# A change to a kernel

A Trainium2 kernel in raw Bass. Each change is traced through the code before it is run; then its result is given, and at the end why.

## The inputs

From the reference program:

~~~python
D_MODEL = 1024
BATCH = 1
SEQ = 256
DEPTH = 2
N_MIXERS = 4
HEAD_DIM = 64
N_HEADS = D_MODEL // HEAD_DIM
ROT_DIM = HEAD_DIM // 4
ROPE_THETA = 500000.0
Q_BLOCK = 128
DIL_CONFIGS = ((128, 1), (512, 4), (2048, 16))
N_HEADS_DIL = 8
DIL_GROUP_WIDTH = N_HEADS_DIL * HEAD_DIM
DIL_IN_WIDTH = len(DIL_CONFIGS) * 3 * DIL_GROUP_WIDTH
IDX_HEADS = 8
IDX_DIM = 64
TOPK_TOKENS = 256
DSA_IN_WIDTH = 3 * D_MODEL + IDX_HEADS * IDX_DIM + IDX_DIM + IDX_HEADS
MOBA_BLOCK = 256
MOBA_TOPK = 3
MOBA_Q_CHUNK = 32
D_FF = 4 * D_MODEL
PLE_DIM = 256
EPS = 1e-6
GRID_W = 64
CTX_LEN = 256
ROPE_THETA_2 = 10000.0
N_MOD = 6
MLA_HEADS = 8
MLA_NOPE = 64
MLA_ROPE = 32
MLA_V = 64
MLA_Q_RANK = 384
MLA_KV_RANK = 256
POOL_WINDOWS = (2, 4, 8, 16)
POOL_WIDTH = 512
POOL_GROUP = POOL_WIDTH // len(POOL_WINDOWS)
MIX0_IN = MLA_Q_RANK + MLA_KV_RANK + MLA_ROPE + POOL_WIDTH
MIX0_OUT = MLA_HEADS * MLA_V + POOL_WIDTH
GQA_HEADS = 8
GQA_KV_HEADS = 2
GQA_HEAD_DIM = 128
D_FF_2 = 2816
CONV_W = 3
def setup_inputs(seed=0):
    out = dict(first_inputs(seed))
    for name, value in second_inputs(seed + 1).items():
        if name != "x":
            out[name + "_2"] = value
    return out
def setup_inputs(seed=0):
    import zlib
    import numpy as np
    out = dict(_drawn_inputs(seed))
    spreads = {}
    factors = {'g_ple': 7.303,
     'ctx_2': 2.94,
     'b_mod_2': 2.848,
     'mla_g_q_2': 8.0,
     'mla_g_kv_2': 8.0,
     'pool_scale_2': 6.97,
     'gqa_g_q_2': 8.0,
     'gqa_g_k_2': 8.0,
     'ffn_conv_b_2': 8.0}
    for name, (base, spread) in spreads.items():
        noise = np.random.default_rng([zlib.crc32(name.encode()), seed]).standard_normal(out[name].shape)
        drawn = base * np.exp(spread * noise) if base else spread * noise
        out[name] = __import__('jax').numpy.asarray(drawn.astype(out[name].dtype))
    for name, factor in factors.items():
        out[name] = (out[name] * factor).astype(out[name].dtype)
    return out
~~~

## The kernel

This version passes the check below. Parts that the changes do not touch are left out, as marked.

~~~python
from contextlib import ExitStack
import concourse.bass as bass
import numpy as np
from concourse import mybir
F32 = mybir.dt.float32
F32R = mybir.dt.float32r
I32 = mybir.dt.int32
ALU = mybir.AluOpType
ACT = mybir.ActivationFunctionType
AX = mybir.AxisListType
P = 128
D = 1024
S = 256
# ... lines 14 to 19 left out
HEADS, HD = 16, 64
# ... lines 21 to 27 left out
SLOT = 2048
RAW = 3
SPLIT = 3
# ... lines 31 to 74 left out
        self.noted, self.seen, self.count, self.engine, self.sems = noted, {}, {}, {}, {}
        self.last = {}
    def raised(self, engine, family, key=None, by=1):
# ... lines 78 to 80 left out
        self.last[engine] = (family, self.count[family])
# ... lines 82 to 86 left out
    def after(self, family, key=None):
        return self.noted[family, key] if self.noted else 1
    def after_phase(self, engine, i):
        last = self.noted["end", (engine, i)] if self.noted else None
# ... lines 91 to 95 left out
def build(nc, A, out, noted, dry_stop=None):
    C = Counting(noted)
    with ExitStack() as ctx:
# ... lines 99 to 110 left out
        whi = sb("whi", [P, SPLIT, SLOT], F32R)
        wlo = sb("wlo", [P, SPLIT, SLOT], F32R)
# ... lines 113 to 116 left out
        uh, ul = u2[:, 0, :, :], u2[:, 1, :, :]
# ... lines 118 to 133 left out
        small = sb("small", [P, 64])
        ident, ones, negtri, negones, perm1, perm_m, perm_g, past = (squares[:, j, :] for j in range(8))
        ps = ctx.enter_context(nc.psum_tensor("ps", [P, 8, 512], F32))
# ... lines 137 to 140 left out
        K = 1024
# ... lines 142 to 147 left out
        k1 = arena("k1", [P, 8, S], 8 * K)
# ... lines 149 to 155 left out
        v2 = arena("v2", [P, 2, 3 * 512], 24 * K)
# ... lines 157 to 199 left out
        phases = []
        def linear(name, W, nk, cols, T, kind, mode="T", m=P, xin=("u", 0), kmax=8, tok0=0, k0=0, split=True, last=None):
            job = dict(kind="linear", name=name, evac=kind, T=T, mode=mode, m=m, x=xin, tok0=tok0, groups=[])
            for g, (c0, nc_) in enumerate(cols):
                grp = []
                nparts = -(-nk // kmax)
                sizes = [nk // nparts + (1 if i < nk % nparts else 0) for i in range(nparts)]
                a = 0
                for kn in sizes:
                    ck = dict(job=job, g=g, k=a, kn=kn, C=nc_, src=W[(k0 + a) * P:(k0 + a + kn) * P, c0:c0 + nc_],
                              r=len(chunks), first=a == 0, last=a + kn == nk)
                    assert kn * nc_ <= SLOT
                    chunks.append(ck)
                    grp.append(ck)
                    a += kn
                job["groups"].append(grp)
            phases.append(job)
            return job
# ... lines 218 to 222 left out
        for l in range(2):
# ... lines 224 to 226 left out
            else:
                phase("scale", pre=("g_mix_pre", l))
            if l == 0:
                Wi = A["w_in_sb"][0]
                linear("stick_qk", Wi, 8, pairs(0, 2 * D), S, "qk1")
                linear("stick_v", Wi, 8, pairs(2 * D, D, 512), S, "v", mode="V", kmax=4)
                phase("stick")
                linear("stick_out", A["w_out_sb"][0], 8, pairs(0, D), S, "y")
            else:
# ... lines 236 to 242 stand in the diff
            phase("join", gain=("g_mix_post", l), pre=("g_ffn_pre", l))
            linear(f"ff_in{l}", A["w_ff_in"][l], 8, pairs(0, DFF), S, "relu2")
            linear(f"ff_out{l}", A["w_ff_out"][l], 32, pairs(0, D), S, "y", xin=("h", 0))
            phases[-1].update(stat="y")
            phase("join", gain=("g_ffn_post", l), pre=("g_ple", l))
            linear(f"ple{l}", A["w_ple"][l], 2, [(0, D)], S, "ple", xin=("p", 0))
            linear(f"gate{l}", A["w_ple_gate"][l], 8, pairs(0, D), S, "gate")
        for l in range(2):
# ... lines 251 to 255 left out
            if l == 0:
                Wi = A["mix0_w_in_2"][0]
                linear("mix_p", Wi, 8, pairs(672, 512), T2, "mixp")
                linear("mix_c", Wi, 8, [(0, 256), (256, 256), (512, 160)], T2, "mixc")
# ... lines 260 to 262 left out
                linear("uv", A["mla_w_uv_2"][0], 2, pairs(0, 512), T2, "v", mode="V", xin=("c", 3))
                linear("pool_w", A["pool_w_2"][0].rearrange("g i o -> (g i) o"), 4, [(0, P)], T2, "poolw", xin=("u", 0))
                phase("softmax", what="mla")
                linear("mix_out", A["mix0_w_out_2"][0], 8, pairs(0, D), T2, "gated", last=(0, 2))
                phases[-1].update(mod=(0, 2), stat="h")
            else:
                Wi = A["gqa_w_in_2"][0]
                linear("gqa_k", Wi, 8, pairs(D, 256), T2, "kg")
                linear("gqa_q", Wi, 8, pairs(0, D), S, "qg")
                linear("gqa_v", Wi, 8, pairs(D + 256, 256), T2, "v", mode="V")
                phase("softmax", what="gqa")
# ... lines 274 to 278 left out
            for n, (f0, nf) in enumerate(halves):
# ... lines 280 to 283 left out
                linear(f"down{l}{n}", Wd, nf, pairs(0, D), Tt, only, xin=("h", 0), k0=f0)
# ... lines 285 to 298 left out
        for r, c in enumerate(chunks):
            c["r"] = c["s"] = r
        mla_i = max((i for i, p in enumerate(phases) if p.get("what") == "mla"), default=None)
        def jobs_at(name):
# ... lines 303 to 308 stand in the diff
            sets.append(dict(i=len(sets), l=a // 12, c0=a % 12, c1=a % 12 + b - a, vecs=(0, 1) if b - a == 2 else (0,)))
        share = dict(stick_qk=1, stick_v=2, stick_out=1, ff_out0=2, dil_qk0=1, dil_v0=1, dil_qk1=1, dil_v1=1,
                     dil_qk2=1, ff_out1=2, up00=4, down00=4, up01=4, down01=4)
        mod_steps, mod_place, mod_dma, mod_tiles = {}, {}, {}, []
        todo = [(st, c, k) for st in sets for c in range(st["c0"], st["c1"], 2) for k in range(KD)]
        free_at, early = 1, 0
        for ck in chunks:
            r, job = ck["r"], ck["job"]
            room = share.get(job["name"], 0)
            if job.get("stat") and ck["g"] + 1 == len(job["groups"]):
# ... lines 319 to 343 left out
        for p in phases:
            before = phases[p["i"] - 1] if p["i"] else None
            p["barrier"] = p["kind"] not in ("join", "scale", "entry", "cnorm") and p["i"] != 1
# ... lines 347 to 383 left out
        gi = 0
# ... lines 385 to 400 left out
        for p in phases:
            if p["kind"] == "linear":
                for g in p["groups"]:
                    group_sem[g[0]["gi"]] = "group_read_v" if p["evac"] in VREADS else "group_read_s"
                if p.get("stat") == "y":
                    group_sem[p["groups"][-1][0]["gi"]] = "group_read_s"
# ... lines 407 to 483 left out
        def softmax_units(what):
            units = []
            if what == "dil":
                for pair in range(4):
                    for q in range(2):
                        for hd in (2 * pair, 2 * pair + 1):
# ... lines 490 to 496 left out
                            units.append(dict(prod=prod, W=3 * nk * P, mask=(0 if q == 0 else 384), vals=vals,
                                              scale=HD ** -0.5, rows=(o, o + 64), pair=pair, q=q, opair=pair, col=q * P))
# ... lines 499 to 512 left out
            if what == "gqa":
                for hd in range(8):
                    for q in range(2):
# ... lines 516 to 518 left out
                        units.append(dict(prod=prod, W=T2, mask=None, vals=vals, scale=P ** -0.5, rows=(0, P),
                                          pair=hd, opair=hd, q=q, col=q * P))
# ... lines 521 to 546 left out
        def at(family, key=None):
            return C.sems[family], C.after(family, key)
# ... lines 549 to 596 left out
        def _(pe):
            def up(family, key=None):
                return C.sems[family], C.raised("tensor", family, key)
            def mm(out_, lhsT, rhs, start, stop):
                return pe.matmul(out_, lhsT, rhs, start=start, stop=stop, skip_group_check=True)
# ... lines 602 to 627 left out
                    pe.wait_ge(*at(group_sem[c["gi"] - 2], ("group", c["gi"] - 2)))
# ... lines 629 to 646 left out
            def swap_pending():
                while pending:
                    q, g = pending.pop()
                    tile, perm, _, _, r = rotation(q, g)
                    pe.wait_ge(*at("group_read_s", ("group", q["groups"][g][0]["gi"])))
# ... lines 652 to 666 left out
            def linear_pe(p):
                T = p["T"]
                idle(p.get("idle", 0))
                for g, grp in enumerate(p["groups"]):
                    for c in grp:
                        if p["evac"] == "gate" and c["first"] and g < 2:
                            pe.wait_ge(*at("moved", ("ple", p["i"] - 1, (c["gi"] % 2) * 2 + 1)))
                        elif c["first"] and c["gi"] >= 2:
                            pe.wait_ge(*at(group_sem[c["gi"] - 2], ("group", c["gi"] - 2)))
                        pe.wait_ge(*at("weights_low", c["s"]))
                        s = c["s"] % SPLIT
                        A_ = acc(c, T)
                        if p["mode"] == "T":
# ... lines 680 to 687 left out
                            for (j, c0, m), k in steps:
# ... lines 689 to 703 left out
                                if tail(p, g) and j == 0 and en:
                                    last.then_inc(*up("first_tile", p["i"]))
# ... lines 706 to 725 left out
                        last.then_inc(*up("weights_used", c["s"]))
# ... lines 727 to 771 left out
            def ple_pe(p, half):
                c = p["groups"][0][0]
                if half == 1:
                    pe.wait_ge(*at("weights_low", c["s"]))
                    pe.wait_ge(*at("operand_low", p["fed"](0)))
                before = 2 if half == 0 else 1
                pe.wait_ge(*at(group_sem[c["gi"] - before], ("group", c["gi"] - before)))
                s = c["s"] % SPLIT
                for g in embedding_banks(p)[2 * half:2 * half + 2]:
# ... lines 781 to 789 left out
                    last.then_inc(*(up("ple_done", (p["i"], g)) if g != embedding_banks(p)[1] else up("weights_used", c["s"])))
            def pool_pe(p):
                c = p["groups"][0][0]
                pe.wait_ge(*at("weights_low", c["s"]))
                pe.wait_ge(*at("rotated", swaps[0] - 1))
                pe.wait_ge(*at("rstd_ready", (latent_i, "kv")))
                s = c["s"] % SPLIT
                pe.wait_ge(*at("operand_low", (latent_i, "pool")))
                for g in range(4):
                    w = [b[:, s, g * P:(g + 1) * P] for b in (whi, wlo)]
                    o = ps[:, 4 + g, :]
                    mm(o, w[0], uh[:, g, :], True, False)
                    mm(o, w[0], ul[:, g, :], False, False)
                    last = mm(o, w[1], uh[:, g, :], False, True)
                last.then_inc(*up("weights_used", c["s"]))
# ... lines 805 to 824 left out
                for k in (2 * q, 2 * q + 1):
                    for t in range(2):
                        last = pe.transpose(ps[:, 4 + q, (k % 2) * S + t * P:(k % 2) * S + (t + 1) * P], xin[:, 2 + t, k * P:(k + 1) * P], ident)
                last.then_inc(*up("turned", ("ctx", q)))
# ... lines 829 to 835 stand in the diff
                kind, i = p["kind"], p["i"]
                if kind not in ("linear", "cnorm"):
                    swap_pending()
                if kind in ("stick", "softmax"):
                    last_linear(i)
                elif kind not in ("apply", "join", "scale", "entry", "cnorm"):
# ... lines 842 to 866 left out
                        mm(ps[:, 4, 0:p["T"]], ones, sq[:, k % 2, 0:p["T"]], k == 0, k == p["n"] - 1).then_inc(
                            *up("stat_summed", (i, k)))
                elif kind == "linear":
                    if p["evac"] == "poolw":
# ... lines 871 to 877 stand in the diff
                        for hd in (2 * j, 2 * j + 1):
                            if hd >= 6:
                                pe.wait_ge(*at("stick_weights", (i, hd - 6)))
                        for keys in range(2):
                            for hd in (2 * j, 2 * j + 1):
                                o, b = (hd % 2) * 64, hd % 6
                                qh = q1[o:o + 64, j, :]
                                if keys == 0:
                                    mm(ps[:, b, 0:256], k1[o:o + 64, j, 0:P], qh, True, False)
                                else:
                                    mm(ps[:, b, 256:384], k1[o:o + 64, j, P:S], qh[:, P:S], False, True).then_inc(*up("scores", (i, hd)))
# ... lines 889 to 917 left out
                elif kind == "softmax":
                    units = softmax_units(p["what"])
                    wide = p["what"] == "dil"
                    bank_w = 384 if wide else 512
                    heads_of = 2 if p["what"] != "gqa" else 1
                    def scores(m):
# ... lines 924 to 930 left out
                        for j, (_, rhs, col) in enumerate(us[0]["prod"]):
                            width = rhs.shape[-1]
                            c0 = 0
                            while c0 < width:
                                w = min(width - c0, bank_w - (col + c0) % bank_w)
                                ends = j + 1 == len(us[0]["prod"]) and c0 + w == width
                                for u in us:
                                    n = u["n"]
                                    lhsT, rhs_, _ = u["prod"][j]
                                    bank = (n % 2) * 2 + (col + c0) // bank_w if wide else n % 4
# ... lines 941 to 954 left out
                    def turn(u):
                        if wide:
# ... lines 957 to 959 left out
                        if p["what"] == "mla" and n < 2:
# ... lines 961 to 966 left out
                        last.then_inc(*up("turned", (i, n)))
                    def attend(m):
                        us = units[m * heads_of:(m + 1) * heads_of]
                        kt = us[0]["W"] // P
# ... lines 971 to 976 stand in the diff
                            for u in us:
                                a, b = u["rows"]
                                o = ps[a:b, 6 + u["pair"] % 2, u["q"] * P:(u["q"] + 1) * P]
# ... lines 980 to 997 stand in the diff
                elif kind in ("final", "dump"):
                    for k in range(8):
                        if kind == "final":
# ... lines 1001 to 1009 left out
        def _(act):
            def up(family, key=None):
                return C.sems[family], C.raised("scalar", family, key)
            def own():
                return C.sems[C.last["scalar"][0]], C.last["scalar"][1]
            def split_high(s):
# ... lines 1016 to 1020 left out
                if s >= SPLIT:
                    act.wait_ge(*at("weights_used", s - SPLIT))
                act.wait_ge(*own())
                nc.scalar.activation(whi[:, s % SPLIT, 0:n], raw[:, c["r"] % RAW, 0:n], ACT.Copy).then_inc(
                    *up("weights_high", s))
            def hidden_high(p, g):
# ... lines 1027 to 1031 left out
                nc.scalar.activation(hh[:, 2 * g * S:2 * (g + 1) * S].rearrange("p (t c) -> p t c", t=2), y[:, 2 * b:2 * b + 2, 0:S], ACT.Copy).then_inc(
                    *up("operand_high", (p["i"], g)))
            def more_rows():
                act.wait_ge(*at("turned", "more_rows"))
                for n, dst in enumerate((convv[:, 0, 0:88], convv[:, 1, 0:88], bmod[:, 0:96])):
                    act.wait_ge(*own())
                    nc.scalar.activation(dst, ps[:, 5, (n + 1) * P:(n + 1) * P + (88, 88, 96)[n]], ACT.Copy).then_inc(*up("scalar_step"))
            def angles_and_conditioning():
# ... lines 1040 to 1046 left out
                nc.scalar.activation(silu[:, 0, :], vec[:, ROW["c_2"]:ROW["c_2"] + 8], ACT.Exp, scale=-1.0).then_inc(
                    *up("scalar_step"))
                act.wait_ge(*own())
                nc.scalar.activation(silu[:, 1, :], vec[:, ROW["c_ctx_2"]:ROW["c_ctx_2"] + 8], ACT.Exp, scale=-1.0).then_inc(
# ... lines 1051 to 1053 left out
            def head_rstd_pending():
                while pending:
# ... lines 1056 to 1060 left out
                    nc.scalar.activation(dst, src, ACT.Ln, scale=1.0 / P, bias=small[:, 40:41]).then_inc(*up("scalar_step"))
                    act.wait_ge(*own())
                    nc.scalar.activation(dst, dst, ACT.Exp, scale=-0.5).then_inc(*up("rstd_ready", ("head", n)))
                    heads[0] += 1
            def hidden_high_conv(p, g):
                for j in range(2):
                    act.wait_ge(*at("group_read_v", (p["i"], g, j)))
                    act.wait_ge(*own())
                    nc.scalar.activation(hid(hh, g - 1 + j, p["T"]), csil[:, j, 0:p["T"]], ACT.Copy).then_inc(
                        *up("operand_high", (p["i"], g, j)))
            def squares_of(p, g):
                T, i = p["T"], p["i"]
                src = y if p["stat"] == "y" else h
                act.wait_ge(*at("group_read_v", ("group", p["groups"][g][0]["gi"])))
# ... lines 1075 to 1086 left out
            def last_tile(p, j):
# ... lines 1088 to 1090 left out
                if p["stat"] == "y":
                    tile = acc(c, S)[:, j, :]
                    act.wait_ge(*(at("weights_used", p["groups"][-1][-1]["s"]) if j else at("first_tile", i)))
# ... lines 1094 to 1096 left out
                    nc.scalar.activation(y[:, 6 + j, 0:S], tile, ACT.Copy, scale=gain(phases[i + 1], 6 + j)).then_inc(
# ... lines 1098 to 1102 left out
            def gains(p, g):
                for k in (2 * g, 2 * g + 1):
                    act.wait_ge(*own())
                    nc.scalar.activation(y[:, k, 0:S], y[:, k, 0:S], ACT.Copy, scale=gain(phases[p["i"] + 1], k)).then_inc(*up("scalar_step"))
            def rstd_of(i, T):
                act.wait_ge(*at("stat_summed", (i, 3)))
                act.wait_ge(*own())
                nc.scalar.activation(lnv[:, 0:T], ps[:, 4, 0:T], ACT.Ln, scale=1.0 / D, bias=small[:, 40:41]).then_inc(
                    *up("scalar_step"))
                act.wait_ge(*own())
                nc.scalar.activation(rstd[:, 0:T], lnv[:, 0:T], ACT.Exp, scale=-0.5).then_inc(
# ... lines 1114 to 1125 left out
            def context_root():
                act.wait_ge(*at("stat_summed", ("ctx", 3)))
                act.wait_ge(*own())
                nc.scalar.activation(rstd[:, S:T2], ps[:, 4, 0:S], ACT.Ln, scale=1.0 / D, bias=small[:, 40:41]).then_inc(*up("scalar_step"))
                act.wait_ge(*own())
                nc.scalar.activation(rstd[:, S:T2], rstd[:, S:T2], ACT.Exp, scale=-0.5).then_inc(*up("rstd_ready", "ctx"))
            def modulated_high(k, s_):
# ... lines 1133 to 1135 left out
                nc.scalar.activation(y[:, k, sl], y[:, k, sl], ACT.Identity, bias=mod_at(0, 0, k, s_), scale=mod_at(0, 1, k, s_)).then_inc(*up("scalar_step"))
                act.wait_ge(*own())
                nc.scalar.activation(uh[:, k, sl], y[:, k, sl], ACT.Copy).then_inc(*up("operand_high", key))
# ... lines 1139 to 1155 left out
            def latent_root(name, n, bank, r):
                act.wait_ge(*at("stat_summed", (latent_i, name)))
                act.wait_ge(*own())
                nc.scalar.activation(lnv[:, :], ps[:, bank, :], ACT.Ln, scale=1.0 / (P * n), bias=small[:, 40:41]).then_inc(*up("scalar_step"))
                act.wait_ge(*own())
                nc.scalar.activation(r, lnv[:, :], ACT.Exp, scale=-0.5).then_inc(*up("rstd_ready", (latent_i, name)))
            def latent_high(k):
                act.wait_ge(*at("normed", (latent_i, k)))
                act.wait_ge(*own())
                nc.scalar.activation(ch[:, k, :], y[:, k, :], ACT.Copy).then_inc(*up("operand_high", (latent_i, k)))
# ... lines 1166 to 1201 left out
            def evac(p, grp):
# ... lines 1203 to 1215 left out
                elif kind == "qk2":
                    grp_no = int(p["name"][-1])
                    act.wait_ge(*own())
                    nc.scalar.activation(qk2[:, grp_no * 8 + g * 2:grp_no * 8 + g * 2 + 2, :], A_, ACT.Copy).then_inc(
                        *up("group_read_s", key))
                elif kind == "v":
# ... lines 1222 to 1229 left out
                    elif name.startswith("dil_v"):
                        c0 = int(name[-1]) * 512 + g * C_
                        for t in range(2):
                            act.wait_ge(*own())
                            nc.scalar.activation(v2[:, t, c0:c0 + C_], src[:, t, :], ACT.Copy, scale=small[:, 48 + t:49 + t]).then_inc(
# ... lines 1235 to 1241 left out
                    nc.scalar.activation(dst, src, ACT.Copy).then_inc(*up("group_read_s", key))
# ... lines 1243 to 1250 left out
                elif kind == "mixc":
                    if g < 2:
                        act.wait_ge(*own())
                        nc.scalar.activation(y[:, 2 * g:2 * g + 2, :], A_, ACT.Copy).then_inc(*up("group_read_s", key))
                    else:
                        act.wait_ge(*own())
                        nc.scalar.activation(y[:, 4, :], A_[:, 0, :], ACT.Copy).then_inc(*up("scalar_step"))
                        act.wait_ge(*own())
                        nc.scalar.activation(kr[0:96, :], A_[0:96, 1, :], ACT.Copy).then_inc(*up("group_read_s", key))
                elif kind == "mixp":
                    for j in range(2):
                        act.wait_ge(*own())
                        nc.scalar.activation(pbuf[:, 2 * g + j, :, PAD:PAD + S], A_[:, j, :].rearrange("p (s c) -> p s c", s=2), ACT.Copy).then_inc(
                            *up("group_read_s", key if j else None))
                elif kind == "uq":
                    act.wait_ge(*own())
                    nc.scalar.activation(qm[0:96, 2 * g:2 * g + 2, :], A_[0:96], ACT.Copy, scale=MLA_HD ** -0.5).then_inc(*up("group_read_s", key))
                elif kind == "uk":
                    for par in range(2):
                        act.wait_ge(*own())
                        nc.scalar.activation(km[0:64, 4 * g + par:4 * g + 4:2, :], A_[64 * par:64 * par + 64], ACT.Copy).then_inc(
                            *up("group_read_s", key if par else None))
                elif kind in ("qg", "kg"):
# ... lines 1274 to 1281 left out
                    nc.scalar.activation(dst, A_, ACT.Copy, scale=vec[:, ROW[gain_]:ROW[gain_] + 1]).then_inc(*up("group_read_s", key))
                elif kind == "poolw":
                    pass
                elif kind == "conv" and g % 2 == 0:
                    l, f0 = p["l"], p["f0"]
                    for j in range(2):
                        f = f0 + g + j
                        act.wait_ge(*own())
                        nc.scalar.activation(cacc[:, j, 0:T], A_[:, j, :], ACT.Identity, bias=convv[:, l, 66 + f:67 + f], scale=convv[:, l, 22 + f:23 + f]).then_inc(
# ... lines 1291 to 1303 left out
            def pool_high(i, t):
                act.wait_ge(*own())
                nc.scalar.activation(uh[:, 4 + t, :], ps[:, 4 + t, :], ACT.Copy, scale=vec[:, ROW["pool_scale_2"] + t:ROW["pool_scale_2"] + t + 1]).then_inc(
                    *up("operand_high", ("pool", t)))
            def context_copied(q):
                act.wait_ge(*at("turned", ("ctx", q)))
                act.wait_ge(*own())
                nc.scalar.activation(h[:, 2 * q:2 * q + 2, S:T2], ps[:, 4 + q, :].rearrange("p (k c) -> p k c", k=2), ACT.Copy).then_inc(
                    *up("turned_copied", ("ctx", q)))
            def mod_rows(r):
# ... lines 1314 to 1318 left out
                nc.scalar.activation(modrow, ps[:, 7, :], ACT.Copy).then_inc(*up("mod_rows", st["i"]))
            nc.scalar.preload_act_table_set("natural_log_exp_and_others")
            for p in phases:
# ... lines 1322 to 1331 left out
                if kind == "init":
# ... lines 1333 to 1343 left out
                    for g in range(4):
# ... lines 1345 to 1347 left out
                        nc.scalar.activation(h[:, 2 * g:2 * g + 2, 0:S], ps[:, 1 + g % 3, :].rearrange("p (k c) -> p k c", k=2), ACT.Copy).then_inc(
                            *up("turned_copied", ("x", g)))
                elif kind == "stats":
# ... lines 1351 to 1368 left out
                    nc.scalar.activation(lnv[:, 0:p["T"]], ps[:, 4, 0:p["T"]], ACT.Ln, scale=1.0 / p["D"], bias=small[:, 40:41]).then_inc(
                        *up("scalar_step"))
                    act.wait_ge(*own())
                    nc.scalar.activation(rstd[:, 0:p["T"]], lnv[:, 0:p["T"]], ACT.Exp, scale=-0.5).then_inc(
                        *up("rstd_ready", i))
                    if i == 1:
                        act.wait_ge(*at("turned", "rows"))
                        act.wait_ge(*own())
                        nc.scalar.activation(vec[:, 0:at_row], ps[:, 0, 0:at_row], ACT.Copy).then_inc(*up("moved", "rows"))
                elif kind == "apply":
                    for k in range(p["n"]):
                        act.wait_ge(*at("normed", (i, k)))
                        dst = ch if p.get("dst") == "c" else uh
                        k_ = p.get("s0", 0) + k if p.get("dst") == "c" else k
                        if "mod" in p:
                            for s_, sl in segs(p["T"]):
# ... lines 1385 to 1389 left out
                                nc.scalar.activation(y[:, k, sl], y[:, k, sl], ACT.Identity, bias=mod_at(l, which, k, s_), scale=mod_at(l, which + 1, k, s_)).then_inc(
                                    *up("scalar_step"))
                        act.wait_ge(*own())
                        nc.scalar.activation(dst[:, k_, 0:p["T"]], y[:, p.get("s0", 0) + k, 0:p["T"]], ACT.Copy).then_inc(
                            *up("operand_high", (i, k)))
                    if i == 2:
                        for s in range(1, SPLIT):
                            split_high(s)
# ... lines 1398 to 1404 stand in the diff
                            nc.scalar.activation(small[:, 48:50], ps[:, 5, 0:2 * P].rearrange("p (t c) -> p t c", t=2)[:, :, 0], ACT.Copy).then_inc(
                                *up("turned_copied", (p["sums"], "root")))
                        if p.get("stat") and grp[0]["g"] >= 1:
                            squares_of(p, grp[0]["g"] - 1)
                            if phases[i + 1]["kind"] == "join":
                                gains(p, grp[0]["g"] - 1)
                        if p["mode"] == "V":
                            head_rstd_pending()
                        for c in grp[:-1]:
                            split_high(c["s"] + SPLIT)
# ... lines 1415 to 1419 left out
                        already = bool(pending) or (p["evac"] == "gate" and grp[-1]["s"] + SPLIT not in early + late)
                        if p["evac"] == "gate" and already:
                            split_high(grp[-1]["s"] + SPLIT)
                        evac(p, grp)
                        if already and p["evac"] != "gate":
                            split_high(grp[-1]["s"] + SPLIT)
# ... lines 1426 to 1433 left out
                        if not already and grp[-1]["s"] + SPLIT not in early + late:
                            split_high(grp[-1]["s"] + SPLIT)
# ... lines 1436 to 1441 left out
                        if p["name"].startswith("ff_out") and grp[0]["g"] == 2:
                            act.wait_ge(*at("turned", (i, "p")))
                            act.wait_ge(*own())
                            nc.scalar.activation(ph_[:, :, :], ps[:, 5, :].rearrange("p (k c) -> p k c", k=2), ACT.Copy).then_inc(
# ... lines 1446 to 1469 left out
                elif kind == "scale":
                    gate = phases[i - 1]
                    act.wait_ge(*at("weights_used", gate["groups"][3][-1]["s"]))
# ... lines 1473 to 1486 left out
                elif kind == "stick":
                    def ex(hd):
# ... lines 1489 to 1493 left out
                        nc.scalar.activation(sbe[:, b, :], sbt[:, b, :], ACT.Exp, scale=-1.0).then_inc(*up("scalar_step"))
# ... lines 1495 to 1499 left out
                    def high(pair):
                        act.wait_ge(*at("attended", (i, 2 * pair + 1)))
                        act.wait_ge(*own())
                        nc.scalar.activation(uh[:, pair, 0:S], ps[:, 6 + pair % 2, 0:S], ACT.Copy).then_inc(
# ... lines 1504 to 1518 left out
                elif kind == "softmax":
                    units = softmax_units(p["what"])
                    N = len(units)
                    def exp_(u):
# ... lines 1523 to 1533 left out
                        nc.scalar.activation(pr[:, n % 4, 0:W], src, ACT.Exp, scale=-1.0 if u["mask"] is not None else 1.0, bias=small[:, b:b + 1], accum_out=small[:, 4 + b:5 + b]).then_inc(
                            *up("weights_exp", (i, n)))
                    def copy_(u):
# ... lines 1537 to 1540 left out
                        if p["what"] == "dil":
                            for half, bank, _ in turn_banks(units, n):
                                act.wait_ge(*at("turned", (i, n, half)))
                                act.wait_ge(*own())
                                nc.scalar.activation(pt[n % 4][:, half * 384:half * 384 + 384], ps[:, bank, 0:384], ACT.Copy).then_inc(
                                    *up("turned_copied", (i, n, half)))
                            C.note("turned_copied", (i, n))
                            return
# ... lines 1549 to 1557 stand in the diff
                            *up("operand_high", (i, u["pair"])))
                    step, lag = (2, 1) if p["what"] == "mla" else (1, 3)
                    for u in units[0:step]:
                        exp_(u)
                    if p["what"] == "mla":
                        pool_high(i, 0)
                        pool_high(i, 1)
                    for n in range(0, N, step):
                        for u in units[n + step:n + 2 * step]:
                            exp_(u)
                        if p["what"] == "mla" and n < 4:
# ... lines 1569 to 1574 stand in the diff
                        if u["ends"]:
                            high_(u)
                elif kind in ("final", "dump"):
                    for k in range(8):
                        act.wait_ge(*at("turned", (i, k)))
                        act.wait_ge(*own())
                        nc.scalar.activation(xin[:, 0:2, k * P:(k + 1) * P], ps[:, 1 + k % 3, 0:S].rearrange("p (t c) -> p t c", t=2), ACT.Copy).then_inc(
# ... lines 1582 to 1587 left out
        def _(dve):
            def up(family, key=None):
                return C.sems[family], C.raised("vector", family, key)
            def own():
                return C.sems[C.last["vector"][0]], C.last["vector"][1]
            def split_low(s):
# ... lines 1594 to 1599 left out
                nc.vector.tensor_tensor(wlo[:, s % SPLIT, 0:n], raw[:, c["r"] % RAW, 0:n], whi[:, s % SPLIT, 0:n].bitcast(F32), ALU.subtract).then_inc(
                    *up("weights_low", s))
# ... lines 1602 to 1624 left out
            def evac(p, grp):
# ... lines 1626 to 1636 left out
                if kind == "y" and not paired(p, g) and not tail(p, g):
                    dve.wait_ge(*at("weights_used", grp[-1]["s"]))
# ... lines 1639 to 1650 left out
                elif kind == "gate":
# ... lines 1652 to 1655 left out
                    dve.wait_ge(*at("weights_used", grp[-1]["s"]))
                    dve.wait_ge(*own())
                    nc.vector.tensor_tensor(ge[:, g % 2, :, :], A_, root_wide(2), ALU.mult).then_inc(*up("group_read_v", key))
                elif kind in ("gated", "gated2") and tail(p, g):
                    l, which = p["mod"]
                    tiles = [(j, s_, sl) for j in range(2) for s_, sl in segs(T)]
                    for j, s_, sl in tiles:
                        k = 2 * g + j
                        if s_ == 0:
                            dve.wait_ge(*(at("weights_used", grp[-1]["s"]) if j else at("first_tile", i)))
# ... lines 1666 to 1669 left out
                elif kind in ("gated", "gated2"):
                    if not paired(p, g):
                        dve.wait_ge(*at("weights_used", grp[-1]["s"]))
# ... lines 1673 to 1703 left out
                elif kind == "conv":
                    dve.wait_ge(*at("weights_used", grp[-1]["s"]))
# ... lines 1706 to 1713 left out
            def pool_low(t):
# ... lines 1715 to 1717 left out
                nc.vector.scalar_tensor_tensor(ul[:, 4 + t, :], ps[:, 4 + t, :], sc, uh[:, 4 + t, :].bitcast(F32), ALU.mult, ALU.subtract).then_inc(
# ... lines 1719 to 1742 left out
            def rotate_pending():
                while pending:
# ... lines 1745 to 1747 left out
                    wide = lambda a: a[0:r, :].rearrange("p (o c) -> p o c", o=1).to_broadcast([r, nt, S])
# ... lines 1749 to 1760 left out
                        t, rs = ((tile, y[:, swaps[0] % 2, :].rearrange("p (t c) -> p t c", t=2)) if q["evac"] == "qg"
                                 else (kg[:, :, :], y[:, 2:4, :]))
# ... lines 1763 to 1790 left out
            def fold_squares(p, g):
                T = p["T"]
                pair = [sq[:, g % 2, j * S:(j + 1) * S] if T == S else sq[:, j, :] for j in range(2)]
# ... lines 1794 to 1834 left out
            def entry_low(k, s_):
# ... lines 1836 to 1838 left out
                nc.vector.tensor_tensor(ul[:, k, sl], y[:, k, sl], uh[:, k, sl].bitcast(F32), ALU.subtract).then_inc(*up("operand_low", key))
# ... lines 1840 to 1887 left out
            for p in phases:
# ... lines 1889 to 1895 left out
                if kind == "init":
                    nc.vector.memset(small[:, :], EPS).then_inc(*up("vector_step"))
# ... lines 1898 to 1934 left out
                elif kind == "apply":
# ... lines 1936 to 1938 left out
                    def low(k):
# ... lines 1940 to 1943 left out
                        nc.vector.tensor_tensor((cl if c else ul)[:, k_, 0:T], y[:, s0 + k, 0:T], (ch if c else uh)[:, k_, 0:T].bitcast(F32), ALU.subtract).then_inc(
# ... lines 1945 to 1975 left out
                elif kind in ("join", "scale"):
                    def scaled(g):
                        yy = y[:, 2 * g:2 * g + 2, 0:S]
                        if g == 3:
                            last = phases[i - 1]["groups"][-1][0]
                            dve.wait_ge(*at("group_read_s", ("group", last["gi"])))
# ... lines 1982 to 1988 left out
                    def residual_low(k):
                        dve.wait_ge(*at("operand_high", (i, k)))
                        dve.wait_ge(*own())
                        nc.vector.scalar_tensor_tensor(ul[:, k, 0:S], h[:, k, 0:S], gain(p, k, "pre"), uh[:, k, 0:S].bitcast(F32), ALU.mult, ALU.subtract).then_inc(
# ... lines 1993 to 2004 left out
                    else:
                        for k in range(6):
                            residual_low(k)
                        gated_embedding(phases[i - 1], 3)
# ... lines 2009 to 2015 stand in the diff
                            first_half_added(p, grp[0]["g"])
                        for c in grp[:-1]:
                            split_low(c["s"] + SPLIT)
# ... lines 2019 to 2027 left out
                        if grp[-1]["s"] + SPLIT not in early + late:
                            split_low(grp[-1]["s"] + SPLIT)
# ... lines 2030 to 2061 left out
                elif kind == "stick":
# ... lines 2063 to 2079 left out
                    def low(pair):
                        dve.wait_ge(*at("operand_high", (i, pair)))
                        dve.wait_ge(*own())
                        nc.vector.tensor_tensor(ul[:, pair, 0:S], ps[:, 6 + pair % 2, 0:S], uh[:, pair, 0:S].bitcast(F32), ALU.subtract).then_inc(
# ... lines 2084 to 2095 left out
                elif kind == "softmax":
                    units = softmax_units(p["what"])
                    N = len(units)
                    def max_(u):
# ... lines 2100 to 2103 left out
                        if u["mask"] is not None:
# ... lines 2105 to 2110 left out
                            nc.vector.tensor_tensor_reduce(
                                thirds(pr[:, n % 4, 0:W]), ps[:, bank:bank + 2, 0:384] if t > 1 else ps[:, bank, 0:384],
                                thirds(masks[:, u["mask"]:u["mask"] + W]),
                                -u["scale"], -NEG, ALU.add, ALU.min, accum_out=small[:, b:b + 1]).then_inc(*up("max_ready", (i, n)))
                        else:
                            dve.wait_ge(*own())
                            nc.vector.tensor_reduce(small[:, b:b + 1], ps[:, n % 4, 0:W], AX.X, ALU.max, negate=True).then_inc(*up("max_ready", (i, n)))
                    def norm_(u):
# ... lines 2119 to 2121 left out
                        nc.vector.reciprocal(small[:, 12 + b:13 + b], small[:, 4 + b:5 + b]).then_inc(*up("vector_step"))
                        dve.wait_ge(*own())
                        nc.vector.tensor_scalar(pr[:, n % 4, 0:W], pr[:, n % 4, 0:W], small[:, 12 + b:13 + b], None, ALU.mult).then_inc(
                            *up("weights_normed", (i, n)))
                    def low_(u):
                        t0 = u["col"] - u["q"] * P
                        dve.wait_ge(*at("operand_high", (i, u["pair"])))
                        dve.wait_ge(*own())
                        nc.vector.tensor_tensor(ul[:, u["opair"], t0:t0 + S], ps[:, 6 + u["pair"] % 2, 0:S], uh[:, u["opair"], t0:t0 + S].bitcast(F32), ALU.subtract).then_inc(
# ... lines 2131 to 2166 left out
def kernel(**inputs):
# ... lines 2168 to 2172 left out
    def program(noted):
        nc = bacc.Bacc("TRN2", target_bir_lowering=False, num_devices=1, dynamic_dma_scratch_size=1024)
        A = {n: nc.dram_tensor("in_" + n, a.shape, mybir.dt.from_np(a.dtype), kind="ExternalInput").ap()
# ... lines 2176 to 2182 left out
~~~

## The check

Each version is built for the chip and then run in the instruction-level simulator with its race detector on. The run must end, and the outputs must be finite and agree with the reference within bounds. A version can fail by a data race, a semaphore race, a deadlock, NaN or inf, wrong values, a read of memory that it has not written, or a refusal by the build. The simulator fills memory that was never written with NaN and refuses most reads of bytes that still belong to an earlier tile.

## Change 1, to the kernel above

~~~diff
--- before.py
+++ after.py
@@ -236,7 +236,10 @@
                 Wi = A["w_in_dil"][0]
                 for g in range(3):
                     linear(f"dil_qk{g}", Wi, 8, pairs(g * 1536, 1024), S, "qk2")
-                    linear(f"dil_v{g}", Wi, 8, [(g * 1536 + 1024, 512)], S, "v", mode="V", kmax=4)
+                    if g < 2:
+                        linear(f"dil_v{g}", Wi, 8, [(g * 1536 + 1024, 512)], S, "v", mode="V", kmax=4)
+                linear("dil_v2", Wi, 8, [(2 * 1536 + 1024, 256)], S, "v", mode="V")
+                linear("dil_w", Wi, 8, [(2 * 1536 + 1280, 256)], S, "v", mode="V")
                 phase("softmax", what="dil")
                 linear("dil_out", A["w_out_dil"][0], 4, pairs(0, D), S, "y")
             phases[-1].update(stat="y")
@@ -303,6 +306,8 @@
             return min((c["r"] for c in chunks if c["job"]["name"] == name), default=len(chunks))
         def unbroken(p, q):
             between = phases[p["i"]:q["i"]]
+            if q["name"] == "dil_w":
+                return False
             return all(o["kind"] == "linear" and "stat" not in o and o["evac"] != "gate" for o in between)
         sets = []
         for a, b in [(n, n + 2) for n in range(0, 16, 2)] + [(16, 20), (20, 24)]:
@@ -829,7 +834,7 @@
             def last_linear(i):
                 if swaps[0]:
                     pe.wait_ge(*at("rotated", swaps[0] - 1))
-                p = phases[i - 1] if phases[i - 1]["evac"] != "poolw" else phases[i - 2]
+                p = phases[i - 1] if phases[i - 1]["name"] not in ("pool_w", "dil_w") else phases[i - 2]
                 for grp in p["groups"][-2:]:
                         pe.wait_ge(*at(group_sem[grp[0]["gi"]], ("group", grp[0]["gi"])))
             for p in phases:
@@ -871,7 +876,7 @@
                         pool_pe(p)
                     elif p["evac"] == "mixp":
                         entry_pe(p)
-                    elif p["evac"] != "ple":
+                    elif p["evac"] != "ple" and p["name"] != "dil_w":
                         linear_pe(p)
                 elif kind == "stick":
                     def z(j):
@@ -971,6 +976,8 @@
                         pe.wait_ge(*at("turned_copied", (i, us[-1]["n"])))
                         if p["what"] == "mla" and m in (0, 2):
                             pe.wait_ge(*at("group_read_v", ("pool", 2 + m // 2)))
+                        if wide and m == 4:
+                            pe.wait_ge(*at("group_read_s", ("group", phases[i - 1]["groups"][0][0]["gi"])))
                         if us[0]["pair"] >= 2:
                             pe.wait_ge(*at("operand_low", (i, us[0]["pair"] - 2)))
                         for k in range(kt):
@@ -980,18 +987,42 @@
                                 last = mm(o, u["vals"][k], pt[u["n"] % 4][:, k * P:(k + 1) * P], k == 0, k == kt - 1)
                                 if k == kt - 1:
                                     last.then_inc(*up("attended", (i, u["n"])))
+                    def last_values(k0, k1):
+                        c = phases[i - 1]["groups"][0][0]
+                        if k0 == 0:
+                            pe.wait_ge(*at("weights_low", c["s"]))
+                        for k in range(k0, k1):
+                            w = [b[:, c["s"] % SPLIT, k * 256:(k + 1) * 256] for b in (whi, wlo)]
+                            for t in range(2):
+                                x = [b[:, k, t * P:(t + 1) * P] for b in (uh, ul)]
+                                o = ps[:, 6 + t, S:2 * S]
+                                mm(o, x[0], w[0], k == 0, False)
+                                mm(o, x[0], w[1], False, False)
+                                last = mm(o, x[1], w[0], False, k == 7)
+                            if k == 0:
+                                last.then_inc(*up("first_tile", i))
+                        if k1 == 8:
+                            last.then_inc(*up("weights_used", c["s"]))
                     N = len(units)
                     M = N // heads_of
                     ahead = dict(mla=2, dil=1, gqa=4)[p["what"]]
                     for m in range(ahead):
                         scores(m)
+                    before_turns = {0: (2, 3), 2: (4, 5), 3: (6, 7)} if wide else {}
+                    before_values = {1: (3, 4), 2: (5, 6), 3: (7, 8)} if wide else {}
+                    if wide:
+                        last_values(0, 2)
                     for m in range(M):
                         if p["what"] != "gqa" and m + ahead < M:
                             scores(m + ahead)
+                        if m in before_turns:
+                            last_values(*before_turns[m])
                         for u in units[m * heads_of:(m + 1) * heads_of]:
                             turn(u)
                         if p["what"] == "gqa" and m + ahead < M:
                             scores(m + ahead)
+                        if m in before_values:
+                            last_values(*before_values[m])
                         if m >= 1:
                             attend(m - 1)
                     attend(M - 1)
@@ -1398,7 +1429,7 @@
                 elif kind == "linear":
                     if "sums" in p:
                         rstd_of(p["sums"], S)
-                    for grp in p["groups"]:
+                    for grp in p["groups"] if p["name"] != "dil_w" else ():
                         if p["name"] == "dil_qk0" and grp[0]["g"] == 2:
                             act.wait_ge(*at("turned", (p["sums"], "root")))
                             act.wait_ge(*own())
@@ -1549,9 +1580,18 @@
                         act.wait_ge(*at("turned", (i, n)))
                         act.wait_ge(*own())
                         nc.scalar.activation(pt[n % 4][:, 0:W], ps[:, 4 + n % 2, 0:W], ACT.Copy).then_inc(*up("turned_copied", (i, n)))
+                    def last_values_copied():
+                        c = phases[i - 1]["groups"][0][0]
+                        act.wait_ge(*at("weights_used", c["s"]))
+                        for t in range(2):
+                            act.wait_ge(*own())
+                            nc.scalar.activation(v2[:, t, 1280:1536], ps[:, 6 + t, S:2 * S], ACT.Copy, scale=small[:, 48 + t:49 + t]).then_inc(
+                                *up("group_read_s", ("group", c["gi"]) if t else None))
                     def high_(u):
                         n = u["n"]
                         act.wait_ge(*at("attended", (i, n)))
+                        if p["what"] == "dil" and u["pair"] == 0:
+                            act.wait_ge(*at("first_tile", i))
                         t0 = u["col"] - u["q"] * P
                         act.wait_ge(*own())
                         nc.scalar.activation(uh[:, u["opair"], t0:t0 + S], ps[:, 6 + u["pair"] % 2, 0:S], ACT.Copy).then_inc(
@@ -1569,6 +1609,8 @@
                             pool_high(i, 2 + n // 2)
                         for u in units[n:n + step]:
                             copy_(u)
+                        if p["what"] == "dil" and n == 8:
+                            last_values_copied()
                         if n >= lag and units[n - lag]["ends"]:
                             high_(units[n - lag])
                     for u in units[N - lag:]:
@@ -2009,7 +2051,7 @@
                         residual_low(6)
                         residual_low(7)
                 elif kind == "linear":
-                    for grp in p["groups"]:
+                    for grp in p["groups"] if p["name"] != "dil_w" else ():
                         if p["mode"] == "V":
                             rotate_pending()
                         if p["evac"] == "gated2" and tail(p, grp[0]["g"]):
~~~

### Trace

1. The hunks in order.
- Phase list: `dil_v2` shrinks to 256 columns in one chunk. A new `dil_w` takes columns 1280:1536 of group 2.
- `unbroken`: returns False for `q["name"] == "dil_w"`.
- `last_linear`: steps back to `phases[i - 2]` for `dil_w`.
- PE linear phase: skips `dil_w`.
- `attend`: at m == 4 waits on `group_read_s` for the `dil_w` group.
- `last_values`: new matmuls from `uh`, `ul`, `whi`, `wlo` into `ps[:, 6 + t, S:2 * S]`, spread over m = 0 to 3. It raises `first_tile` and `weights_used`.
- ACT: the linear loop skips `dil_w`. `last_values_copied` fills `v2[:, t, 1280:1536]` at n == 8. `high_` of pair 0 waits `first_tile`.
- DVE: the linear loop skips `dil_w`.

2. Shapes. The `dil_w` chunk has kn = 8 and C = 256, so 8*256 = 2048 = `SLOT`, and the assert holds. `dil_v2` is the same. Two chunks existed before (4*512 each), and two exist now. For `dil_v2`, `c0 = int(name[-1]) * 512 + g * C_` = 1024, which fills 1024:1280. `last_values_copied` fills 1280:1536. Together they cover the third group of `v2`, and the scale `small[:, 48 + t:49 + t]` is the same on both paths. The weights are read as `k * 256:(k + 1) * 256` in the slot, which matches a chunk laid out k by k with C = 256.

3. Does skipping `dil_w` in the ACT and DVE loops lose a weight split? For `dil_w`'s one chunk ACT's loop would issue `split_high(grp[-1]["s"] + SPLIT)` and DVE's loop `split_low(grp[-1]["s"] + SPLIT)`, unless the slot is in `early + late`. The lines that build `early` and `late`, and the scheduling after `unbroken`, are left out. This stays open.

4. Unit order for "dil": pair, then q, then head. With `heads_of` = 2, m = 2*pair + q, so there are 16 units and M = 8. Pair 0 is m = 0, 1; pair 1 is m = 2, 3; pair 2 is m = 4, 5. `ahead` is 1.

5. PE order by hand, with LV(k) for `last_values(k, k + 1)`:
- before the loop: scores(0), LV(0), LV(1)
- m = 0: scores(1), LV(2), turns
- m = 1: scores(2), turns, LV(3), attend(0)
- m = 2: scores(3), LV(4), turns, LV(5), attend(1)
- m = 3: scores(4), LV(6), turns, LV(7), attend(2)
- m = 4: scores(5), turns, attend(3)
- m = 5: scores(6), turns, attend(4), with the new wait.

6. Is the input still intact when LV reads it? `high_` of pair 0 writes `uh[:, 0, ...]` after `attended` of unit 3, raised by attend(1). LV(0) precedes that on PE, and the Trainium skill's TensorE page says matmuls complete in program order. `first_tile` only repeats this. Pair 1 writes `uh[:, 1, ...]` after attend(3), which is past LV(7). The `ul` writes follow `operand_high`. No operand is overwritten early.

7. Can the new waits hang? attend(4) needs ACT's `group_read_s`, raised after `copy_` of unit 8. That copy needs the turns of m = 4, issued before attend(4). `weights_used` comes from LV(7) at m = 3. There is no cycle in these lines. Units of pair 2 (heads 4, 5) are the first to use columns 256 and up of each 512-wide group, so m == 4 is the right place for the values.

8. `last_linear` now takes `dil_v2`, one group, with its `group_read_s`. ACT evacuates `dil_qk2` ahead of it and raises on the same engine, so banks 0 to 3 are free for scores.

9. What do the accumulation flags do in bank 6? LV opens a group there: `mm(o, x[0], w[0], k == 0, False)` starts only at k = 0, in `ps[:, 6, 256:512]` for t = 0. That group stays open until k = 7. In between, attend(0) runs `mm(o, u["vals"][k], pt..., k == 0, k == kt - 1)` with o = `ps[a:b, 6 + u["pair"] % 2, 0:128]`, and pair 0 gives bank 6. The two heads have rows 0:64 and 64:128, which make up all four quadrants. `mm` passes `start` straight through, and `skip_group_check=True` asks that no group check object.

10. The Trainium skill's PSUM page states that a `first_mm` matmul clears the written bits over the whole 2 KiB bank on each quadrant it writes, not just over its own columns. A later matmul without it overwrites where the bit is clear. So attend(0)'s k == 0 matmuls clear the bits of columns 256:512 of bank 6 on all partitions. LV(4) follows with start False, and its first matmul overwrites the sum of k = 0..3. Its other two set-bit matmuls then add.

11. The same happens again. attend(1) starts in bank 6 after LV(5), and LV(6) overwrites k = 4, 5. At the end bank 6 holds only k = 6 and 7, a quarter of the contraction of 8.

12. Could a simulator clear only the output's own columns? The passing stick phase suggests not: `mm(ps[:, b, 256:384], ..., False, True)` has start False on its first write, and relies on the neighbouring `ps[:, b, 0:256]` start to clear those bits. Bits left there by earlier heads (`hd % 6`) would otherwise accumulate.

13. Bank 7 (t = 1): pair 1's first start is in attend(2), at m = 3 after LV(7). That group is already closed, and data is not cleared, so token rows 128:256 come out right. The fault is for tokens 0:128, heads 4 to 7, of the third dilated group. `last_values_copied` copies this into `v2[:, 0, 1280:1536]`, and attend(4) onward uses it.

14. Bank sharing between engines. `high_` of pair 0 runs in ACT's n = 6 trip and reads `ps[:, 6, 0:256]`. It is ordered after attend(1), but nothing orders it against LV(7), which writes `ps[:, 6, 256:512]`. Likewise `last_values_copied` reads bank 7 while attend(3) may write its lower half. The bytes are disjoint, but the skill's PSUM page calls such access a collision on one bank and quadrant. Whether the detector works by bytes or by bank is not shown, and overlap depends on timing.

15. Weighing. The cleared bits do not depend on schedule, since PE order alone produces them: bank 6 loses six of eight k tiles and stays finite. That should shift the dilated attention output of the first 128 tokens well past rounding. The bank overlap is the rival and is met only if it is counted by bank. The hidden split schedule is a smaller risk. The forecast is finite wrong values.

Verdict before the run: it gives wrong values (chance of passing: 10 in 100).

### Result

The version failed with a data race.

~~~text
PsumBankConflict: PSUM bank conflict (core 0): PE WRITE(ps) and the earlier Activation READ(ps) both use PSUM bank 6, partitions 0-31, and nothing orders them: the earlier instruction is Activation instruction #387 and engine PE is only synchronized with Activation instructions through #386.
Prior Instruction I-12222 : ACT Activation wait:S[turned_copied]>=19 out=[dt.float32r@u2_set:[[8192, 128], [1, 256]]] in=[dt.float32@ps_set+3072:[[4096, 128], [1, 256]], 0, 1, 0] func=ActivationFunctionType.Copy  update:S[operand_high]++1
Current Instruction I-4065 :  PE Matmult out=[dt.float32@ps_set+3328:[[4096, 128], [1, 256]]] in=[dt.float32r@whi_set+3840:[[6144, 128], [1, 256]], dt.float32r@u2_set+3584:[[8192, 128], [1, 128]]] start_tensor_calc=False stop_tensor_calc=False tile_size=(128, 128) tile_position=(0, 0) 
~~~

## Trying a fix

Step 14 found this: Matmult I-4065 (`ps_set+3328`, slot offset 1792) is LV(7); I-12222, Activation #387, is `high_` of pair 0. All LV matmuls and their copy must precede `attend(0)`, which also cures steps 10 and 11 and the bank 7 overlap.

~~~diff
--- before.py
+++ after.py
@@ -977,5 +977,5 @@
                         if p["what"] == "mla" and m in (0, 2):
                             pe.wait_ge(*at("group_read_v", ("pool", 2 + m // 2)))
-                        if wide and m == 4:
+                        if wide and m == 0:
                             pe.wait_ge(*at("group_read_s", ("group", phases[i - 1]["groups"][0][0]["gi"])))
                         if us[0]["pair"] >= 2:
@@ -1009,6 +1009,5 @@
                     for m in range(ahead):
                         scores(m)
-                    before_turns = {0: (2, 3), 2: (4, 5), 3: (6, 7)} if wide else {}
-                    before_values = {1: (3, 4), 2: (5, 6), 3: (7, 8)} if wide else {}
+                    before_turns = {0: (2, 5), 1: (5, 8)} if wide else {}
                     if wide:
                         last_values(0, 2)
@@ -1022,6 +1021,4 @@
                         if p["what"] == "gqa" and m + ahead < M:
                             scores(m + ahead)
-                        if m in before_values:
-                            last_values(*before_values[m])
                         if m >= 1:
                             attend(m - 1)
@@ -1610,5 +1607,5 @@
                         for u in units[n:n + step]:
                             copy_(u)
-                        if p["what"] == "dil" and n == 8:
+                        if p["what"] == "dil" and n == 2:
                             last_values_copied()
                         if n >= lag and units[n - lag]["ends"]:
~~~

LV(7) now comes before the turns of m = 1, and `attend(0)` waits for both copies, so banks 6 and 7 have one user at a time and each sum closes before another start. ACT copies after `copy_` of unit 2, whose turns already follow LV(7), so no cycle appears in printed lines. The left-out turn banks, weight splits and bank 7 `mod_rows` ordering remain risks, as does a second fault hidden by the early stop. A pass is likely. Chance of passing: 80 in 100.

The patched version passed the check.

The run confirms that order and sums now hold in the check; the patched version was not run on a chip. This is a cure. "All LV matmuls and their copy must precede `attend(0)`" asks too much: the bank 7 copy need only precede `attend(2)`, bank 7's first attention write. Given up is the later place of k = 3 to 7, which change 1 spread over m = 1 to 3. The `first_tile` wait stays, redundant.

## Why change 1 failed

Two engines that touch one PSUM bank and quadrant must be ordered, disjoint columns included; the Trainium skill's PSUM page gives that rule. Before the change, the next PE write to bank 6 after `attend(1)` in the printed lines was `attend(4)`, whose `operand_low` wait follows `high_` and `low_` of pair 0. A chip could be harmed: that page measured `PSUM_COLLISION` for overlapping TensorE writes and ScalarE reads, with mostly wrong data for the reader.

The trace in hindsight. Step 14 found the exact pair, then left it open with "Whether the detector works by bytes or by bank is not shown". The check's own list of failures names a data race without limiting it to shared bytes, and the PSUM page gives the rule per bank and quadrant. Step 15 therefore ranked it too low: a missing order is found on the way, before outputs are compared.

Step 14 also missed the DVE side: `low_` of pair 0 reads the same half of bank 6, with no printed wait holding k = 7 against it. Its second pair, `last_values_copied` against `attend(3)` in bank 7, looks equally unordered in the printed lines. Neither is reported, and the patched version orders both.

Steps 9 to 11 stand by the PSUM page and PE order. The wrong values that they predict were not reached, because the run stopped at the race. The patched version closes the group before `attend(0)`.

Step 15 states their effect too narrowly. `v2[:, 0, ...]` holds values for key tokens 0:128, so the damage is likely not confined to outputs of the first 128 tokens; the lines that build `vals` are left out.

To carry over. When a change puts matmuls into the unused columns of a PSUM bank that another engine reads or writes, require an order between them per bank and quadrant even for disjoint bytes, and check that no other `start` in that bank and quadrant falls inside the open group. Rank a missing order above a value fault that only the output comparison would show.
